# A change to a kernel

A Trainium2 kernel in raw Bass. Each change is traced through the code before it is run; then its result is given, and at the end why.

## The inputs

From the reference program:

~~~python
D_MODEL = 1024
BATCH = 1
SEQ = 512
DEPTH = 1
CTX_LEN = 256
GRID_W = 64
N_HEADS = 16
N_KV_HEADS = 4
GROUP = N_HEADS // N_KV_HEADS
HEAD_DIM = D_MODEL // N_HEADS
ATTN_WIDTH = N_HEADS * HEAD_DIM
KV_WIDTH = N_KV_HEADS * HEAD_DIM
WINDOW = 128
Q_BLOCK = 128
ROPE_BASE = 10000.0
CONV_WIDTH = D_MODEL
CONV_SIZE = 3
N_EXPERTS = 16
EXPERT_FF = D_MODEL
CAPACITY_FACTOR = 2
N_MOD = 6
IN_WIDTH = ATTN_WIDTH + 2 * KV_WIDTH + 3 * CONV_WIDTH + 2 * D_MODEL
EPS = 1e-6
NEG_INF = -1e30
GMLP_WIDTH = 768
GMLP_GROUPS = 4
GMLP_GROUP_DIM = GMLP_WIDTH // GMLP_GROUPS
GMLP_CHUNK = 128
HEAD_DIM_2 = 64
HEADS_PER_GROUP = 4
DILATED_GROUPS = ((128, 1), (512, 4), (2048, 16))
N_ATTN_GROUPS = 3
N_ATTN_HEADS = N_ATTN_GROUPS * HEADS_PER_GROUP
ATTN_WIDTH_2 = N_ATTN_HEADS * HEAD_DIM_2
ATTN_OUT_WIDTH = HEADS_PER_GROUP * HEAD_DIM_2
ATTN_BLOCK = 128
ROPE_THETA = 500000.0
ROT_DIM = HEAD_DIM_2 // 4
N_BRANCHES = 2
D_FF = 2816
CONV_WIDTH_2 = 3
_drawn_inputs = setup_inputs
def setup_inputs(seed=0):
    out = dict(first_inputs(seed))
    for name, value in second_inputs(seed + 1).items():
        if name != "x":
            out[name + "_2"] = value
    return out
def setup_inputs(seed=0):
    import zlib
    import numpy as np
    out = dict(_drawn_inputs(seed))
    spreads = {}
    factors = {'ctx': 3.696,
     'norm1_g': 5.212,
     'attn_sink': 8.0,
     'norm2_g': 6.415,
     'mix_norm_g_2': 4.801,
     'gmlp_norm_g_2': 8.0,
     'ffn_norm_g_2': 11.121,
     'conv_b_2': 31.946,
     'final_norm_g_2': 8.07}
    for name, (base, spread) in spreads.items():
        noise = np.random.default_rng([zlib.crc32(name.encode()), seed]).standard_normal(out[name].shape)
        drawn = base * np.exp(spread * noise) if base else spread * noise
        out[name] = jnp.asarray(drawn.astype(out[name].dtype))
    for name, factor in factors.items():
        out[name] = (out[name] * factor).astype(out[name].dtype)
    return out
~~~

## The kernel

This version passes the check below. Parts that the changes do not touch are left out, as marked.

~~~python
from contextlib import ExitStack
import numpy as np
import concourse.bass as bass
from concourse import mybir
P = 128
T = 512
D = 1024
L = 256
NE = 16
CAP = 64
FF = 2816
F32 = mybir.dt.float32
# ... lines 13 to 39 left out
    def tick(self, key, by=1):
# ... lines 41 to 53 left out
    def wait_ge(self, signal, key):
        if self.counting:
            return
        value = signal.value[key]
        if self.met.get(signal.name, 0) < value:
            self.met[signal.name] = value
            self.e.wait_ge(signal.sem, value)
class Slab:
    def __init__(self, key, sources, nk, cols, slot, place, before, after):
        self.key, self.sources, self.nk, self.cols, self.slot = key, sources, nk, cols, slot
        self.raw = place[:, 0:nk * cols].rearrange("p (k n) -> p k n", n=cols)
        self.flat = place[:, 0:nk * cols]
        self.before, self.after, self.turn = before, after, None
# ... lines 67 to 72 left out
def emit(nc, a, out, top):
# ... lines 74 to 81 left out
    S = {}
    for name in (
# ... lines 84 to 88 left out
        "v_lo v_take v_norm v_put v_soft v_turn v_rope v_conv v_mod v_set v_trig v_route v_gather v_expert "
# ... lines 90 to 92 left out
        S[name] = Signal(name, top.enter_context(nc.semaphore(name)))
    ps = top.enter_context(nc.psum_tensor("ps", [P, 8 * 512], F32))
    def bank(b, lo=0, hi=512):
        return ps[:, b * 512 + lo:b * 512 + hi]
# ... lines 97 to 210 left out
    hls = [[b[:, lo:lo + 512].rearrange("p (i m) -> p i m", m=P) for lo in (0, 512)] for b in (hl, Yh, Yl)]
# ... lines 212 to 264 left out
    hfhv, hflv = chunks(hfh[:, :]), chunks(hfl[:, :])
    as_ = at("as_", 2 * 514, F32, sq + 27648)
    av = as_[:, :].rearrange("p (m t) -> p m t", t=514)
    ac = at("ac", 1024, F32, sq + 28680)
    acv = chunks(ac[:, :])
    otok = at("otok", 4096, F32, sq + 8192)
    ov = otok[:, :].rearrange("p (i d) -> p i d", d=D)
    slabs, splits, last_in, in_ring, last_split = {}, [], {}, [], {}
    w_mod, w_in, w_in2 = a["w_mod"][0], a["w_in"][0], a["w_in_2"][0]
    def rows(w, k0, nk, c0, cols):
        return w[k0 * P:(k0 + nk) * P, c0:c0 + cols].rearrange("(k p) n -> p k n", p=P)
    def slab(key, sources, nk, cols, slot=None, place=None, after=(), split=True):
        if slot is None:
            n = len(in_ring) % 4
            in_ring.append(key)
            slot, place = f"ring{n}", ring[n]
        s = slabs[key] = Slab(key, sources, nk, cols, slot, place, last_in.get(slot), after)
        last_in[slot] = s
# ... lines 283 to 289 stand in the diff
    def piece(key, w, k0, nk, c0, cols=256, split=True, slot=None, place=None):
        slab(key, [(0, cols, rows(w, k0, nk, c0, cols))], nk, cols, slot, place, split=split)
    early = [4, 0, 5, 1, 6, 2, 7, 3]
    early_places = [("md0", md[0]), ("md1", md[1]), ("md2", md[2]), ("ring2", ring[2])]
    piece("k", w_in, 0, 8, 1024)
    for j, n in enumerate(early):
        piece(("mod", n), w_mod, 0, 8, 256 * n, 256, False, *early_places[j % 4])
        if j == 1:
            piece("v", w_in, 0, 8, 1280)
    in_ring.append(None)
    fills = [("q", 0, 0)]
    piece(("q", 0, 0), w_in, 0, 8, 0, P)
    n = 8
    for g in range(4):
        piece(("q", g, 1), w_in, 0, 8, 256 * g + P, P)
        fills.append(("q", g, 1))
        for j in (0, 2, 1):
            piece(("mod", n), w_mod, 0, 8, 256 * n, split=False)
            n += 1
            if j == 1 and g < 3:
                piece(("q", g + 1, 0), w_in, 0, 8, 256 * (g + 1), P)
                fills.append(("q", g + 1, 0))
            piece(("conv", g, j), w_in, 0, 8, 1536 + 1024 * j + 256 * g)
            fills.append(("conv", g, j))
# ... lines 314 to 334 left out
        slot, place, after = turns[(len(slabs) - first) % len(turns)]
# ... lines 336 to 367 left out
        piece(("wo2", n), a["w_out_2"][0], 0, 8, 256 * n)
    for half in range(2):
        o0 = 1408 * half
        for n in range(6):
            w = 256 if n < 5 else 128
            piece(("up", half, n), wup, 0, 8, o0 + 256 * n, w)
            piece(("val", half, n), wup, 0, 8, FF + o0 + 256 * n, w)
        for n in range(4):
            piece(("dn", half, n, 0), wdn, 11 * half, 6, 256 * n)
            piece(("dn", half, n, 1), wdn, 11 * half + 6, 5, 256 * n)
    def after_split(s):
        return splits[s.turn + 1] if s.turn + 1 < len(splits) else None
    where, final = {}, {}
    def hi_lo(s):
        n = s.nk * s.cols
        return [h[:, 0:n].rearrange("p (k n) -> p k n", n=s.cols) for h in s.halves]
    first_second = slabs[("u2", 0)].turn
    def split_free(s):
# ... lines 386 to 391 stand in the diff
        k = 4 * it + (0, 2, 3, 4)[place]
        return upto(4 * it + (2, 3, 4)[place]) - upto(k)
    def tensor(engine):
        pe = Engine(engine)
        free = {b: [] for b in range(8)}
        turn = {"banks": [1, 2, 3], "n": 0}
        used = {}
        def mm(o, l, r, start, stop):
            return pe.e.matmul(o, l, r, start=start, stop=stop, skip_group_check=True)
        def tr(o, i, idn):
            return pe.e.transpose(o, i, idn)
        def hold(b, frees):
            for signal, key in free[b]:
                pe.wait_ge(S[signal], key)
            free[b] = frees
        def take(key, frees):
            b = where[key] = turn["banks"][turn["n"] % len(turn["banks"])]
            turn["n"] += 1
            hold(b, frees)
            return b
        def need(ready):
            for signal, key in ready:
                pe.wait_ge(S[signal], key)
        def steps(keys, hh, hl, N, frees, moving=None):
            parts = [slabs[k] for k in keys]
            nm, tot = parts[0].cols // P, sum(s.nk for s in parts)
            name, base = keys[-1], 0
            if len(parts) > 1:
                for m in range(nm):
                    take((name, m), frees(m))
            for s in parts:
                wh, wl = hi_lo(s)
                for m in range(nm):
                    if len(parts) == 1:
                        take((name, m), frees(m))
# ... lines 427 to 433 stand in the diff
                        mm(o, wh[:, k, c], hl[:, kk, 0:N], False, False)
                        i = mm(o, wl[:, k, c], hh[:, kk, 0:N], False, kk == tot - 1)
                        if kk == tot - 1:
                            i.then_inc(*S["pe_group"].tick((name, m)))
                            final[s.key] = (name, m)
                        elif k == s.nk - 1 and m == nm - 1:
                            i.then_inc(*S["pe_group"].tick((s.key, "used")))
                            final[s.key] = (s.key, "used")
                        if k % 2 or k == s.nk - 1:
                            yield m, k
                base += s.nk
        def lin(*args, behind=None):
            for m, k in steps(*args):
                if behind:
                    behind(m, k)
        def wide(key, hh, hl, N, frees, moving):
            s = slabs[key]
            wh, wl = hi_lo(s)
# ... lines 452 to 458 stand in the diff
                    mm(o, wh[:, k, c], hh[:, k, 0:N], k == 0, False)
                    mm(o, wh[:, k, c], hl[:, k, 0:N], False, False)
                    i = mm(o, wl[:, k, c], hh[:, k, 0:N], False, k == s.nk - 1)
                    if k == s.nk - 1:
                        i.then_inc(*S["pe_group"].tick((key, m)))
                        final[key] = (key, m)
                yield k
        def lin_n(key, hh, hl, toks, frees, moving=None):
            s = slabs[key]
            wh, wl = hi_lo(s)
# ... lines 469 to 475 stand in the diff
                    mm(o, hl[:, k, cols], wh[:, k, :], False, False)
                    i = mm(o, hh[:, k, cols], wl[:, k, :], False, k == s.nk - 1)
                i.then_inc(*S["pe_group"].tick((key, n)))
            final[key] = (key, len(toks) - 1)
        turn["banks"] = [0, 1, 2, 3, 4, 5]
        def turn_vec(key, src, n, frees, ready):
            b = take(key, frees)
            need(ready)
            tr(bank(b, 0, n), src, ident[0:n, 0:n]).then_inc(*S["pe_turn"].tick(key))
        turn_vec("c", crow[0:16, :], 16, [("a_take", ("c", 1))], [("id_in", "id"), ("c_in", "c")])
        turn_vec("vec", vrow[0:96, :], 96, [("v_turn", "vec")], [("vec_in", "vec")])
        def to_t(name, src, ntile, blocks):
            for c in blocks:
                b = take((name, c), [("v_turn" if c % 2 else "a_turn", (name, c))])
                for i in range(ntile):
                    pe.wait_ge(S[f"{name}{i}_in"], (name, i))
                    t = tr(bank(b, i * P, (i + 1) * P), src[:, i, c * P:(c + 1) * P], ident)
                t.then_inc(*S["pe_turn"].tick((name, c)))
# ... lines 494 to 517 left out
        def keys(c):
            for part in range(2):
                for name, th, tl in (("x", Hh, Hl), ("ctx", HCh, HCl)):
# ... lines 521 to 524 left out
                    for m in range(2):
                        w = slice(m * P, (m + 1) * P)
                        o = bank(4, m * L, m * L + L) if name == "ctx" else bank(m)
                        if part == 0:
                            pe.wait_ge(S["a_hi"], ("k", 1))
                            mm(o, kh[:, c, w], th[:, c, :], c == 0 and (name == "x" or m == 0), False)
                            pe.wait_ge(S["v_lo"], ("k", 1))
                            mm(o, kl[:, c, w], th[:, c, :], False, False)
                        else:
                            i = mm(o, kh[:, c, w], tl[:, c, :], False, c == 7)
                            if c == 7:
                                i.then_inc(*S["pe_group"].tick(("ck" if name == "ctx" else "k", m)))
        def values_of(c):
            for name, th, tl, N in (("x", Hh, Hl, T), ("ctx", HCh, HCl, L)):
# ... lines 539 to 541 left out
                for n in range(N // P):
# ... lines 543 to 546 left out
                    pe.wait_ge(S["v_lo"], ("v", 1))
                    mm(o, th[:, c, w], vl[:, c, :], False, False)
                    i = mm(o, tl[:, c, w], vh[:, c, :], False, c == 7)
                    if c == 7:
                        i.then_inc(*S["pe_group"].tick(("cv" if name == "ctx" else "v", n)))
        to_t("x", xtok, 4, range(8))
        mod_raw(0)
        norms("x", diag[:, 256:768])
        to_t("ctx", ctok, 2, range(4))
        mod_sum(0)
        to_t("ctx", ctok, 2, range(4, 8))
        mod_raw(1)
        turn_vec("vec2", vrow2[0:112, :], 112, [("v_turn", "vec2")], [("vec2_in", "vec2")])
        norms("ctx", diag[:, 0:256])
        mod_sum(1)
        keys(0)
        for c in (1, 3, 5):
            mod_raw(c + 1)
            keys(c)
            mod_sum(c + 1)
            mod_raw(c + 2)
            values_of(c // 2)
# ... lines 569 to 575 stand in the diff
        for _ in steps([("q", 0, 0)], Hh, Hl, T, lambda m: [("v_rope", (("q", 0, 0), "cos"))]):
# ... lines 577 to 583 stand in the diff
                frees = lambda m: [("v_rope", (key, "cos"))]
            else:
                frees = lambda m: [("a_take" if key[2] == 0 else "v_conv", (key, m))]
            return steps([key], Hh, Hl, T, frees)
        def scores(g, n):
            b, jj = n % 4, n // 4
            lo, hi = max(0, b - 1) * P, min(4, b + 2) * P
            W = hi - lo
            for i in range(2):
                idx = 2 * jj + i
                w0, c0 = (4 * 512, 3 * 512 + 256) if i else (3 * 512 - W, 3 * 512)
                S0, S1 = ps[:, w0:w0 + W], ps[:, c0:c0 + 256]
                qa = Q[:, idx, b * P:(b + 1) * P]
                pe.wait_ge(S["a_rope"], ("q", g, jj))
                pe.wait_ge(S["v_rope"], ("q", g, jj))
                if i == 0:
                    hold("scores", [("a_soft", (g, n, 1))])
                mm(S0, qa, Kh[:, g, lo:hi], True, False)
                mm(S0, qa, Kl[:, g, lo:hi], False, False)
# ... lines 603 to 623 left out
        def values(g, n):
            b = n % 4
            lo = max(0, b - 1)
            nch = min(4, b + 2) - lo
# ... lines 628 to 630 left out
            for c in range(nt):
                vv = Vx[:, lo + c, g * 64:(g + 1) * 64] if c < nch else Vc[:, c - nch, g * 64:(g + 1) * 64]
# ... lines 633 to 637 left out
        def mod_sums(n):
            pe.wait_ge(S["v_mod"], (n, 7))
            hold(5, [("v_mod", (n, "out"))])
            for h in range(2):
                o = acc2[:, n % 2 * 256 + h * P:n % 2 * 256 + (h + 1) * P]
                i = mm(bank(5, 256 + h, 257 + h), o, onesrow[:, 0:1], True, True)
            i.then_inc(*S["pe_mod"].tick((n, "sum")))
        free["scores"] = free[2] + free[3] + free[4]
        def beside():
            for key in fills[1:]:
# ... lines 648 to 651 left out
        turn["banks"] = [0, 1]
        scored = turned = None
        for it in range(32):
            g, n = it // 8, it % 8
            scores(g, n)
            for _ in range(paced(it, 0)):
                next(more)
            if turned:
                values(*turned)
            for _ in range(paced(it, 1)):
                next(more)
            turned = scored
            if turned:
                turn_p(*turned)
            if it % 2 == 0 and it >= 2:
                mod_sums(8 + it // 2 - 1)
            scored = (g, n)
            for _ in range(paced(it, 2)):
# ... lines 670 to 679 stand in the diff
            for n in range(4):
                lin([(gate, n)], Hh, Hl, T, lambda m: [("a_take", ((gate, n), m))])
                lin([(proj, n)], yh, yl, T, lambda m: [("v_take", ((proj, n), m))], lambda k: [("v_put", (part, k))])
        pe.wait_ge(S["router_in"], "router")
        pe.wait_ge(S["v_mod"], (23, "out"))
        hold(5, [("v_route", "dlb")])
        for k in range(8):
            i = mm(ps[0:16, 5 * 512:5 * 512 + 1], wrv[:, k, :], sh2[:, k:k + 1], k == 0, k == 7)
        i.then_inc(*S["pe_route"].tick("bias"))
        pe.wait_ge(S["v_route"], "dlb")
        hold(7, [("v_route", "lg"), ("a_norm", ("x1", "root"))])
        mm(bank(7, 64, 80), onesrow[0:16, 0:P], dlb, True, True).then_inc(*S["pe_route"].tick("bias2"))
        pe.wait_ge(S["v_route"], "both")
        hold(6, [("v_route", "bothp"), ("v_route", "lg0")])
        for r in range(2):
            for half in range(2):
                i = mm(ps[64 * half:64 * half + 64, 6 * 512 + 128 + 8 * r:6 * 512 + 136 + 8 * r], ident[:, r:P:2],
                       both[:, half:16:2], True, True)
        i.then_inc(*S["pe_route"].tick("bothp"))
        turn["banks"] = [0, 1, 2, 3]
# ... lines 700 to 749 left out
        def gather(q):
            pe.wait_ge(S["v_gather"], ("G", q))
            for c in range(8):
                b = take(("xe", q, c), [("a_gather", ("xe", q, c, 1))])
                pe.wait_ge(S["v_gather" if q or c > 1 else "g_gather"], ("lo", q, c))
# ... lines 755 to 815 left out
        turn["banks"] = [5, 6]
# ... lines 817 to 864 left out
        turn["banks"], turn["n"] = [5, 6], 0
# ... lines 866 to 869 left out
        turn["banks"], turn["n"] = [2, 3, 4, 7, 1, 5, 6], 0
# ... lines 871 to 883 left out
        turn["banks"], turn["n"] = [0, 1, 2, 3, 4, 5, 6, 7], 0
# ... lines 885 to 904 left out
        turn["banks"] = [0, 1]
# ... lines 906 to 987 left out
        turn["banks"] = [0, 1, 2, 3, 4, 5, 6, 7]
        lin(["bb"], ybhv, yblv, T, lambda m: [("v_take", ("bb", m))], lambda k: [("v_put", ("yb", k, 3))])
        turn["banks"] = [0, 1, 2, 3, 4, 5, 6]
# ... lines 991 to 1013 left out
        for half in range(2):
# ... lines 1015 to 1019 left out
            if half:
                turn["banks"], turn["n"] = [0, 1, 2], 0
# ... lines 1022 to 1036 left out
    def scalar(engine):
# ... lines 1038 to 1049 left out
        def hi(s):
            if s is None or s.key in split:
                return
            split.add(s.key)
            wh = s.halves[0]
            n = s.nk * s.cols
            for h in range(2):
                c = slice(h * n // 2, (h + 1) * n // 2)
                ac_.wait_ge(S[s.slot], s.key)
                if s.turn > 2:
                    ac_.wait_ge(S[split_free(s)[0]], split_free(s)[1])
                act(wh[:, c], s.flat[:, c], ACT.Copy).then_inc(*S["a_hi"].tick((s.key, h)))
        def ahead(key):
            s = slabs[key]
            hi(s)
            if after_split(s) is not slabs["u2", 0]:
                hi(after_split(s))
# ... lines 1067 to 1103 left out
        hi(slabs["k"])
# ... lines 1105 to 1114 left out
        for c in range(8):
# ... lines 1116 to 1119 left out
            if c == 1:
                hi(slabs["v"])
        hi(slabs["q", 0, 0])
# ... lines 1123 to 1129 left out
        ac_.wait_ge(S["pe_group"], ("ck", 1))
        act(cs, bank(4), ACT.Copy).then_inc(*S["a_take"].tick("ck"))
        ac_.wait_ge(S["a_take"], "ck")
        act(ct[:, :], cs, ACT.Copy).then_inc(*S["a_rope"].tick(("ck", "t")))
        twice("ck", 0, cs[:, 0:L], KCh)
        twice("ck", 1, cs[:, L:2 * L], KCh)
# ... lines 1136 to 1143 left out
            if key != ("q", 0, 0):
                ac_.wait_ge(S["v_rope"], ("q", g - (m == 0), 1 - m))
            act(tbr[:, :], u, ACT.Copy, scale=0.125).then_inc(*S["a_rope"].tick((key, "t")))
            for par in range(2):
                if g:
                    ac_.wait_ge(S["pe_score"], (g - 1, 4 * m + 3, 1))
                i = act(Q[0:64, 2 * m + par, :], u[64 * par:64 * par + 64, :], ACT.Copy, scale=0.125)
            i.then_inc(*S["a_rope"].tick(key))
        def fill(key):
            s = slabs[key]
            for m in range(s.cols // P):
                for kk in range(4):
                    if kk == 0 and owed:
                        query_hi(owed.pop())
                    if kk == 3 and key[0] == "q":
                        owed.append(key)
                    if kk == 3 and key[0] == "conv" and key[2] == 0:
                        ac_.wait_ge(S["pe_group"], (key, m))
# ... lines 1162 to 1168 stand in the diff
            W = P * (min(4, n % 4 + 2) - max(0, n % 4 - 1))
            it = 8 * g + n
            for i in range(2):
                h, k = 4 * g + 2 * (n // 4) + i, 8 * (n % 2) + i
                nm, su, es = (small[:, b + k:b + k + 1] for b in (16, 32, 48))
                lo = 3 * 512 + 256 if i else 3 * 512 - W
                ac_.wait_ge(S["v_soft"], (g, n, "nm", i))
                act(es, sink[:, h:h + 1], ACT.Exp, bias=nm)
                if it > 1:
                    ac_.wait_ge(S["pe_turn"], turned_last((it - 2) // 8, (it - 2) % 8))
                else:
                    ac_.wait_ge(S["v_rope"], ("k", 1))
                act(pbuf[n % 2][:, i, 0:W + 256], ps[:, lo:lo + W + 256], ACT.Exp, bias=nm, accum=su).then_inc(
                    *S["a_soft"].tick((g, n, i)))
        def turn_p(g, n):
            b = n % 4
            nt = min(4, b + 2) - max(0, b - 1) + 2
            for c0 in range(0, nt, 2):
                w = (min(nt, c0 + 2) - c0) * 256
                ac_.wait_ge(S["pe_turn"], (g, n, c0))
                if g or n:
                    it = 8 * g + n - 1
                    ac_.wait_ge(S["pe_value"], (it // 8, it % 8))
                else:
                    ac_.wait_ge(S["v_rope"], ("ck", 1))
                act(M[:, 2560 + c0 * 256:2560 + c0 * 256 + w], bank(6 + (c0 // 2) % 2, 0, w), ACT.Copy).then_inc(
                    *S["a_turn"].tick((g, n, c0)))
        def values(g, n):
            ac_.wait_ge(S["pe_value"], (g, n))
            act(oT[:, 2 * g + n // 4, n % 4 * P:(n % 4 + 1) * P], bank(5, 0, P), ACT.Copy).then_inc(
# ... lines 1199 to 1206 stand in the diff
                yield from fill(key)
        more = beside()
        for _ in range(early_units):
            next(more)
        scored = turned = None
        for it in range(32):
            g, n = it // 8, it % 8
            soft(g, n)
            for _ in range(paced(it, 0)):
                next(more)
            if turned:
                values(*turned)
            for _ in range(paced(it, 1)):
                next(more)
            turned = scored
            if turned:
                turn_p(*turned)
            scored = (g, n)
# ... lines 1225 to 1245 left out
        def split_m(c):
            ac_.wait_ge(S["pe_group"], final.get(("ga", 3)))
# ... lines 1248 to 1252 left out
        for c in range(8):
            ac_.wait_ge(S["pe_group"], final.get(("pc", 3)))
# ... lines 1255 to 1285 left out
        def turn_x(c):
            ac_.wait_ge(S["pe_turn"], ("ht", c))
            ac_.wait_ge(S["pe_group"], final.get(("pa", 3)))
# ... lines 1289 to 1309 left out
        def hi_part(q, c):
# ... lines 1311 to 1317 left out
            act(gathered(q, c)[0], htv[:, :, c * P:(c + 1) * P], ACT.Copy).then_inc(*S["a_gather"].tick(("hi", q, c)))
# ... lines 1319 to 1374 left out
        hi(slabs["u2", 0])
# ... lines 1376 to 1380 left out
        hi(slabs["u2", 1])
# ... lines 1382 to 1426 left out
        free_at = [("pe_group", final.get(("b0", 3))), ("v_take", (("b0", 3), 1)), ("m_out", "m")]
# ... lines 1428 to 1445 left out
                ac_.wait_ge(S["pe_score"], (0, 3, 1, 2))
            for i in range(2):
                r = slice(64 * i, 64 * i + 64)
                if m:
                    for half in (slice(0, 64), slice(64, 128)):
                        t = act(k2hv[half, g, i, :], u[r, :], ACT.Copy)
                else:
                    t = act(q2v[0:64, g, i, :], u[r, :], ACT.Copy, scale=0.125)
            t.then_inc(*S["a_rope"].tick((jj, g, m)))
        def fill2(key):
            s = slabs[key]
            for m in range(2):
                for kk in range(4):
                    if kk == 3 and key[0] == "g1":
                        c = 2 * key[1] + m
                        ac_.wait_ge(S["v_take"], (key, m))
                        act(sg1[:, c, :], sg1[:, c, :], ACT.Sigmoid).then_inc(*S["a_take"].tick((key, m)))
                    if kk == 0 and owed:
# ... lines 1464 to 1470 stand in the diff
            for i in range(2):
                n = 6 * (r % 2) + i
                nm, su = small[:, 98 + n:99 + n], small[:, 100 + n:101 + n]
                ac_.wait_ge(S["v_soft"], (jj, r, "nm", i, 2))
                if jj or r > 1:
                    k = 4 * jj + r - 2
                    ac_.wait_ge(S["pe_turn"], (k // 4, k % 4, 4, 2))
                act(ppv[r % 2][:, i, :], ps[:, 1792:2560] if i else ps[:, 1024:1792], ACT.Exp, bias=nm, accum=su).then_inc(
                    *S["a_soft"].tick((jj, r, i, 2)))
        def turn2(jj, r):
            for c0 in (0, 2, 4):
                ac_.wait_ge(S["pe_turn"], (jj, r, c0, 2))
                if jj or r:
                    k = 4 * jj + r - 1
                    ac_.wait_ge(S["pe_value"], (k // 4, k % 4, 2))
                act(pT2[:, c0 * 256:c0 * 256 + 512], bank(6 + (c0 // 2) % 2), ACT.Copy).then_inc(
                    *S["a_turn"].tick((jj, r, c0, 2)))
        def values2(jj, r):
# ... lines 1489 to 1524 left out
        hi(slabs["bb"])
        values2(*turned)
        turn2(*scored)
        hi(slabs["wo2", 0])
# ... lines 1529 to 1532 left out
        def first_half():
            for i in (0, 2):
                ac_.wait_ge(S["pe_turn"], ("out", 0, i))
                ac_.wait_ge(S["pe_group"], final.get(("val", 1, 5)))
# ... lines 1537 to 1544 left out
        for n in range(4):
            ahead(("wo2", n))
            for c in (2 * n, 2 * n + 1):
                put_scaled("x3", c, [("v_take", ("x3", c)), ("pe_group", final.get(("g1", 3)))], ffng)
# ... lines 1549 to 1554 left out
        for half in range(2):
            for n in range(6):
# ... lines 1557 to 1563 left out
                for m in range(2 if n < 5 else 1):
                    ac_.wait_ge(S["v_take"], (("val", half, n), m))
                    ac_.wait_ge(S["pe_group"], final.get(("dn", 0, 3, 1) if half else ("wo2", 3)))
# ... lines 1567 to 1593 left out
    def vector(engine):
# ... lines 1595 to 1607 left out
        def lo_half(s):
            if s is None or split.get(s.key) == 2:
                return
            h = split.get(s.key, 0)
            split[s.key] = h + 1
            wh, wl = s.halves
            n = s.nk * s.cols
            c = slice(h * n // 2, (h + 1) * n // 2)
            v.wait_ge(S["a_hi"], (s.key, h))
            tt(wl[:, c], s.flat[:, c], wh[:, c].bitcast(F32), ALU.subtract).then_inc(*S["v_lo"].tick((s.key, h)))
        def lo(s):
            lo_half(s)
            lo_half(s)
        def ahead(key):
            s = slabs[key]
            lo(s)
            if after_split(s) is not slabs["u2", 0]:
                lo(after_split(s))
# ... lines 1626 to 1683 left out
        lo(slabs["k"])
# ... lines 1685 to 1692 left out
        for c in range(0, 8, 2):
# ... lines 1694 to 1701 left out
            if c < 6:
                mod_row(c + 2)
                if c == 0:
                    lo(slabs["v"])
# ... lines 1706 to 1709 left out
        def rotate(group, key, b, u, before):
# ... lines 1711 to 1714 left out
            v.e.stream_shuffle(u[:, 512:1024], b, half_turn).then_inc(*S["v_rope"].tick((key, "turn")))
            tt(u[:, 0:512], b, cos, ALU.mult).then_inc(*S["v_rope"].tick((key, "cos")))
        def twice_lo(key, m, src, t, dst):
            v.wait_ge(S["a_rope"], ("ck", "t") if key == "ck" else (key, m, "t"))
# ... lines 1719 to 1723 left out
        lo(slabs["q", 0, 0])
        for m in range(2):
            rotate(("k", m), ("k", m), bank(m), kr[m], [("v_put", ("x", 7))])
            S["v_rope"].value["k", m, "cos"] = S["v_rope"].value[("k", m), "cos"]
        for m in range(2):
            twice_lo("ck", m, cs[:, m * L:m * L + L], ct[:, m * L:m * L + L], KCl)
        twice_lo("k", 0, kr[0][:, 0:512], kt[:, 0:T], Kl)
        def query_lo(key):
            _, g, m = key
            v.wait_ge(S["a_rope"], (key, "t"))
            if g:
                v.wait_ge(S["pe_score"], (g - 1, 4 * m + 3, 1))
            for par in range(2):
                r = slice(64 * par, 64 * par + 64)
                i = stt(Q[64:128, 2 * m + par, :], tb2[r, 0:512], 0.125, tbr[r, :].bitcast(F32), ALU.mult, ALU.subtract)
            i.then_inc(*S["v_rope"].tick(key))
        def fill(key):
            s = slabs[key]
# ... lines 1742 to 1747 stand in the diff
                        rotate((key, m), key, b, tb2, last)
                        owed.append(key)
                    if kk == 3 and key[0] == "conv":
                        c = 2 * key[1] + m
                        y = yf[:, c, :]
                        v.wait_ge(S["pe_group"], (key, m))
                        if key[2] == 2:
                            v.wait_ge(S["a_take"], (("conv", key[1], 0), m))
                            v.wait_ge(S["g_set"], "ends")
                            if c:
                                v.wait_ge(S["v_conv"], ("z", c - 1))
                            tt(z[:, 1:513], b, us[:, m, :], ALU.mult).then_inc(*S["v_conv"].tick((key, m)))
                            v.wait_ge(S["v_conv"], (key, m))
                            v.wait_ge(S["x_out"], "x")
                            ts1(y, z[:, 0:512], cw[:, c:c + 1], ALU.mult).then_inc(*S["v_conv"].tick(("z0", c)))
                            v.wait_ge(S["v_conv"], ("z0", c))
                            stt(y, z[:, 1:513], cw[:, 8 + c:9 + c], y, ALU.mult, ALU.add).then_inc(
                                *S["v_conv"].tick(("z1", c)))
                            v.wait_ge(S["v_conv"], ("z1", c))
                            stt(y, z[:, 2:514], cw[:, 16 + c:17 + c], y, ALU.mult, ALU.add).then_inc(
                                *S["v_conv"].tick(("z", c)))
                        if key[2] == 1:
                            v.wait_ge(S["v_conv"], ("z", c))
                            tt(y, y, b, ALU.mult).then_inc(*S["v_conv"].tick((key, m)))
# ... lines 1772 to 1779 stand in the diff
                s = slabs["mod", n]
                o = acc2[:, n % 2 * 256:n % 2 * 256 + 256]
                for k in range(8):
                    v.wait_ge(S[s.slot], s.key)
                    if k == 0:
                        v.wait_ge(S["a_take"], ("c", 0))
                        if n > 9:
                            v.wait_ge(S["pe_mod"], (n - 2, "sum"))
                        else:
                            v.wait_ge(S["v_turn"], "vec2")
                        ts1(o, s.raw[:, 0, :], cTv[:, 0, 0:1], ALU.mult).then_inc(*S["v_mod"].tick((n, 0)))
                    else:
                        v.wait_ge(S["v_mod"], (n, k - 1))
                        stt(o, s.raw[:, k, :], cTv[:, k, 0:1], o, ALU.mult, ALU.add).then_inc(*S["v_mod"].tick((n, k)))
                    if k % 2:
                        yield
        def mod_sums(n):
            v.wait_ge(S["pe_mod"], (n, "sum"))
            tt(modv[:, 2 * n:2 * n + 2, 0], bank(5, 256, 258), bmod[:, 2 * n:2 * n + 2], ALU.add).then_inc(
                *S["v_mod"].tick((n, "out")))
        def soft(g, n):
            W = P * (min(4, n % 4 + 2) - max(0, n % 4 - 1))
            it = 8 * g + n
            for i in range(2):
                k = 8 * (n % 2) + i
                lo = 3 * 512 + 256 if i else 3 * 512 - W
# ... lines 1806 to 1808 left out
                v.e.reduce_max(small[:, k:k + 1], ps[:, lo:lo + W + 256], axis=AX.X).then_inc(
                    *S["v_soft"].tick((g, n, "max", i)))
            for i in range(2):
                h, k = 4 * g + 2 * (n // 4) + i, 8 * (n % 2) + i
                v.wait_ge(S["sink_in"], "sink")
                v.wait_ge(S["v_soft"], (g, n, "max", i))
                ts(small[:, 16 + k:17 + k], small[:, k:k + 1], sink[:, h:h + 1], -1.0, ALU.max, ALU.mult).then_inc(
                    *S["v_soft"].tick((g, n, "nm", i)))
        def normalise(g, n):
            W = P * (min(4, n % 4 + 2) - max(0, n % 4 - 1))
            for i in range(2):
                k = 8 * (n % 2) + i
                su, es = small[:, 32 + k:33 + k], small[:, 48 + k:49 + k]
                v.wait_ge(S["a_soft"], (g, n, i))
                tt(su, su, es, ALU.add).then_inc(*S["v_soft"].tick((g, n, "sum", i)))
                v.wait_ge(S["v_soft"], (g, n, "sum", i))
                v.e.reciprocal(su, su).then_inc(*S["v_soft"].tick((g, n, "inv", i)))
                v.wait_ge(S["v_soft"], (g, n, "inv", i))
                p = pbuf[n % 2][:, i, 0:W + 256]
                ts1(p, p, su, ALU.mult).then_inc(*S["v_soft"].tick((g, n, "p", i)))
# ... lines 1829 to 1834 stand in the diff
            v.wait_ge(S["pe_group"], ("v", 2 * n + 1))
# ... lines 1836 to 1842 stand in the diff
            for key in fills[1:]:
                for _ in fill(key):
                    if n % 2 == 0:
                        next(mods, None)
                    n += 1
                    yield
            for _ in mods:
                pass
        more = beside()
        for _ in range(early_units):
            next(more)
        for it in range(32):
            g, n = it // 8, it % 8
            soft(g, n)
            for _ in range(paced(it, 0)):
                next(more)
            normalise(g, n)
            for _ in range(paced(it, 1)):
                next(more)
            if it % 2 == 0 and it >= 2:
                mod_sums(8 + it // 2 - 1)
            for _ in range(paced(it, 2)):
# ... lines 1865 to 1871 stand in the diff
        for c in range(8):
            left("y", c, yf, yh, yl)
        for n in range(4):
            ahead(("gc", n))
            ahead(("pc", n))
            for m in range(2):
                c = 2 * n + m
                v.wait_ge(S["pe_group"], (("pc", n), m))
                v.wait_ge(S["a_take"], (("gc", n), m))
# ... lines 1881 to 1886 stand in the diff
            left("o", c, oT, yh, yl)
        def trig():
            def chain(i, key):
                i.then_inc(*S["v_trig"].tick(key))
                v.wait_ge(S["v_trig"], key)
            v.wait_ge(S["pos_in"], "pos")
            chain(cp(ang, posi), 0)
            chain(ts1(ang, ang, cst[:, C_FREQ:C_FREQ + 1], ALU.mult), 1)
            yield
            chain(ts1(tn, ang, TWO_PI_INV, ALU.mult), 2)
            yield
            chain(ts1(tn, tn, MAGIC, ALU.add), 3)
            yield
            chain(ts1(tn, tn, MAGIC, ALU.subtract), 4)
            yield
            chain(ts(nh, tn, 1.0 / 2048, MAGIC, ALU.mult, ALU.add), 5)
            yield
            chain(ts(nh, nh, MAGIC, 2048.0, ALU.subtract, ALU.mult), 6)
# ... lines 1905 to 1999 left out
        def lo_part(q, c):
            v.wait_ge(S["a_gather"], ("hi", q, c))
            hi_, lo_ = gathered(q, c)
            tt(lo_, htv[:, :, c * P:(c + 1) * P], hi_, ALU.subtract).then_inc(*S["v_gather"].tick(("lo", q, c)))
# ... lines 2004 to 2087 left out
        lo_half(slabs["u2", 0])
        left_scaled("f", 0, gg)
        for c in range(2, 8):
            next(back)
            left_scaled("f", c - 1, gg)
            if c == 3:
                lo_half(slabs["u2", 0])
        left_scaled("f", 7, gg)
        lo(slabs["u2", 1])
# ... lines 2097 to 2189 left out
        v.wait_ge(S["pe_group"], final.get(("b0", 3)))
        cp(idb2[:, :], ident).then_inc(*S["v_set"].tick("idb2"))
        for n in range(3):
            ahead(("av", n))
        turn8 = list(range(8, 16)) + list(range(8)) + list(range(16, 32))
        def rope_lo(jj, g, m):
            u = tb[:, 512:1024]
            v.wait_ge(S["a_rope"], (jj, g, m, "t"))
            v.wait_ge(S["m_out"], "m")
            if jj:
                v.wait_ge(S["pe_score"], (0, 3, 1, 2))
            for i in range(2):
                r = slice(64 * i, 64 * i + 64)
                if m:
                    for half in (slice(0, 64), slice(64, 128)):
                        t = tt(k2lv[half, g, i, :], u[r, :], tbr2[r, :].bitcast(F32), ALU.subtract)
                else:
                    t = stt(q2v[64:128, g, i, :], u[r, :], 0.125, tbr2[r, :].bitcast(F32), ALU.mult, ALU.subtract)
            t.then_inc(*S["v_rope"].tick((jj, g, m)))
        def fill2(key):
            s = slabs[key]
# ... lines 2211 to 2216 stand in the diff
                        if (jj, g, m) != (0, 0, 0):
                            last = (jj, g, m - 1) if m else (jj, g - 1, 1) if g else (jj - 1, 2, 1)
                            v.wait_ge(S["a_rope"], last)
                            v.wait_ge(S["v_rope"], last)
                        v.wait_ge(S["v_trig"], "cos2")
                        v.e.stream_shuffle(tb[:, 0:512], b, turn8).then_inc(*S["v_rope"].tick((jj, g, m, "turn")))
                        tt(tb[:, 512:1024], b, cos, ALU.mult).then_inc(*S["v_rope"].tick((jj, g, m, "cos")))
                        owed.append((jj, g, m))
                    if kk == 3 and key[0] == "g1":
                        c = 2 * key[1] + m
                        v.wait_ge(S["pe_group"], (key, m))
                        v.wait_ge(S["x_out2"], "x")
# ... lines 2229 to 2236 stand in the diff
                n = 6 * (r % 2) + i
                v.wait_ge(S["pe_score"], (jj, r, 1, 2))
                v.e.reduce_max(small[:, 96 + n:97 + n], ps[:, 1792:2560] if i else ps[:, 1024:1792], axis=AX.X).then_inc(
                    *S["v_soft"].tick((jj, r, "max", i, 2)))
            for i in range(2):
                n = 6 * (r % 2) + i
                v.wait_ge(S["v_soft"], (jj, r, "max", i, 2))
                if jj or r > 1:
                    k = 4 * jj + r - 2
                    v.wait_ge(S["pe_turn"], (k // 4, k % 4, 4, 2))
                ts1(small[:, 98 + n:99 + n], small[:, 96 + n:97 + n], -1.0, ALU.mult).then_inc(
                    *S["v_soft"].tick((jj, r, "nm", i, 2)))
        def normalise2(jj, r):
            for i in range(2):
                n = 6 * (r % 2) + i
                su, p = small[:, 100 + n:101 + n], ppv[r % 2][:, i, :]
                v.wait_ge(S["a_soft"], (jj, r, i, 2))
                v.e.reciprocal(su, su).then_inc(*S["v_soft"].tick((jj, r, "inv", i, 2)))
# ... lines 2255 to 2291 left out
        lo(slabs["bb"])
        values2(*turned)
        lo(slabs["wo2", 0])
# ... lines 2295 to 2315 left out
        lo(slabs["up", 0, 0])
        lo(slabs["val", 0, 0])
# ... lines 2318 to 2321 left out
        def first_half():
            for i in (1, 3):
                v.wait_ge(S["pe_turn"], ("out", 0, i))
                v.wait_ge(S["pe_group"], final.get(("val", 1, 5)))
# ... lines 2326 to 2388 left out
    def gpsimd(engine):
# ... lines 2390 to 2401 left out
        def turned(key, u):
            g_.wait_ge(S["v_rope"], (key, "turn"))
# ... lines 2404 to 2412 left out
        for key in fills:
            if key[0] == "q":
                turned(key, tb2)
        for c in range(2):
            g_.wait_ge(S["a_gather"], ("hi", 0, c))
            hi_, lo_ = gathered(0, c)
            tt(lo_, htv[:, :, c * P:(c + 1) * P], hi_, ALU.subtract).then_inc(*S["g_gather"].tick(("lo", 0, c)))
# ... lines 2420 to 2425 left out
        g_.wait_ge(S["pe_group"], final.get(("b0", 3)))
        g_.e.dma_start(mk2[:, :], a["const_c"]).then_inc(*S["mask2_in"].tick("mask2", 16))
        for jj in range(2):
            for g in range(3):
                for m in range(2):
                    w, u = tb[:, 0:512], tb[:, 512:1024]
                    g_.wait_ge(S["v_rope"], (jj, g, m, "turn"))
# ... lines 2433 to 2441 left out
        g_.wait_ge(S["pe_group"], final.get(("wo2", 3)))
# ... lines 2443 to 2464 left out
    def over(s):
        if s.turn is not None:
            return "v_lo", (s.key, 1)
# ... lines 2468 to 2538 left out
~~~

## The check

Each version is built for the chip and then run in the instruction-level simulator with its race detector on. The run must end, and the outputs must be finite and agree with the reference within bounds. A version can fail by a data race, a semaphore race, a deadlock, NaN or inf, wrong values, a read of memory that it has not written, or a refusal by the build. The simulator fills memory that was never written with NaN and refuses most reads of bytes that still belong to an earlier tile.

## Change 1, to the kernel above

~~~diff
--- before.py
+++ after.py
@@ -283,7 +283,7 @@
         if split:
             s.turn = len(splits)
             splits.append(s)
-            into = "x" if key == ("q", 0, 0) else s.turn % 2
+            into = "x" if key == ("q", 0, 0) else s.turn if s.turn < 2 else (s.turn + 1) % 2
             s.halves = wsx if into == "x" else (wsq if ("u2", 0) in slabs else wsp)[into]
             s.last = last_split.get(into)
             last_split[into] = s
@@ -386,6 +386,8 @@
         if s.turn in (first_second, first_second + 1):
             return "pe_down", ("d", 15, 3)
         return "pe_group", final.get(s.last.key)
+    def half_of(s, k):
+        return 0 if 2 * (k + 1) <= s.nk else 1
     early_units, units = 4, 4 * 7 + 8 * 12
     def paced(it, place):
         upto = lambda k: (units - early_units) * k // 128
@@ -427,7 +429,7 @@
                     o = bank(where[name, m], 0, N)
                     for k in range(s.nk):
                         c, kk = slice(m * P, (m + 1) * P), base + k
-                        pe.wait_ge(S["v_lo"], (s.key, 1))
+                        pe.wait_ge(S["v_lo"], (s.key, half_of(s, k)))
                         if moving:
                             need(moving(kk))
                         mm(o, wh[:, k, c], hh[:, kk, 0:N], kk == 0, False)
@@ -452,7 +454,7 @@
             for m in range(s.cols // P):
                 take((key, m), frees(m))
             for k in range(s.nk):
-                pe.wait_ge(S["v_lo"], (key, 2 * k // s.nk))
+                pe.wait_ge(S["v_lo"], (key, half_of(s, k)))
                 need(moving(k))
                 for m in range(s.cols // P):
                     c, o = slice(m * P, (m + 1) * P), bank(where[key, m], 0, N)
@@ -469,7 +471,7 @@
             for n, cols in enumerate(toks):
                 o = bank(take((key, n), frees(n)), 0, s.cols)
                 for k in range(s.nk):
-                    pe.wait_ge(S["v_lo"], (key, 1))
+                    pe.wait_ge(S["v_lo"], (key, half_of(s, k)))
                     if moving:
                         need(moving(k))
                     mm(o, hh[:, k, cols], wh[:, k, :], k == 0, False)
@@ -569,7 +571,7 @@
             mod_sum(c + 2)
             keys(c + 1)
         keys(7)
-        final["k"] = ("k", 1)
+        final["k"] = ("ck", 1)
         free[0], free[1] = [("v_rope", ("k", 0, "cos"))], [("v_rope", ("k", 1, "cos"))]
         free[4] = [("a_take", "ck")]
         turn["banks"] = [6, 7]
@@ -577,7 +579,7 @@
             pass
         for c in range(3, 8):
             values_of(c)
-        final["v"] = ("v", 3)
+        final["v"] = ("cv", 1)
         free[2], free[3], free[5] = [("v_take", ("v", 0))], [("v_take", ("v", 1))], [("v_take", "cv")]
         def fill(key):
             if key[0] == "q":
@@ -670,10 +672,10 @@
                 next(more)
         for _ in more:
             pass
-        mod_sums(23)
         values(*turned)
         turn_p(*scored)
         values(*scored)
+        mod_sums(23)
         free[2] = free[3] = free[4] = free["scores"]
         turn["banks"] = [0, 1, 2, 3, 4, 5, 6]
         for gate, proj, part in (("gc", "pc", "y"), ("ga", "pa", "o")):
@@ -1162,7 +1164,7 @@
                         if key[1]:
                             ac_.wait_ge(S["v_conv"], (("conv", key[1] - 1, 2), m))
                         act(us[:, m, :], bank(where.get((key, m), 0)), ACT.Copy).then_inc(*S["a_take"].tick((key, m)))
-                    if m == 0 and kk == 1 and key != fills[0]:
+                    if m == 0 and kk == 0 and key != fills[0]:
                         hi(after_split(s))
                     yield
         def soft(g, n):
@@ -1199,8 +1201,8 @@
                 *S["a_value"].tick((g, n)))
         for _ in fill(fills[0]):
             pass
+        hi(slabs["q", 0, 1])
         query_hi(owed.pop())
-        hi(slabs["q", 0, 1])
         hi(slabs["conv", 0, 0])
         def beside():
             for key in fills[1:]:
@@ -1464,7 +1466,7 @@
                         rope_hi(*owed.pop())
                     if kk == 3 and key[0] == "qk":
                         owed.append((key[1], key[2], m))
-                    if m == 0 and kk == 1:
+                    if m == 0 and kk == 0:
                         hi(after_split(s))
                     yield
         def soft2(jj, r):
@@ -1742,6 +1744,8 @@
             for m in range(s.cols // P):
                 b = bank(where.get((key, m), 0))
                 for kk in range(4):
+                    if m == 0 and kk in (1, 2) and key != fills[0]:
+                        lo_half(after_split(s))
                     if kk == 3 and key[0] == "q":
                         i = queries.index(key)
                         last = [("a_rope", queries[i - 1]), ("v_rope", queries[i - 1])] if i else [("v_put", ("ctx", 7, "n"))]
@@ -1772,8 +1776,6 @@
                             S["v_conv"].value["y", c] = S["v_conv"].total
                     if kk == 1 and owed:
                         query_lo(owed.pop())
-                    if m == 0 and kk in (2, 3) and key != fills[0]:
-                        lo_half(after_split(s))
                     yield
         def mod_beside():
             for n in range(8, 24):
@@ -1829,6 +1831,7 @@
         queries = [k for k in fills if k[0] == "q"]
         for _ in fill(fills[0]):
             pass
+        lo(slabs["q", 0, 1])
         twice_lo("k", 1, kr[1][:, 0:512], kt[:, T:2 * T], Kl)
         query_lo(owed.pop())
         for n in range(2):
@@ -1836,7 +1839,6 @@
             cp(Vx[:, 2 * n:2 * n + 2, :], bank(2 + n)).then_inc(*S["v_take"].tick(("v", n)))
         v.wait_ge(S["pe_group"], ("cv", 1))
         cp(Vc[:, :, :], bank(5)).then_inc(*S["v_take"].tick("cv"))
-        lo(slabs["q", 0, 1])
         lo(slabs["conv", 0, 0])
         def beside():
             mods, n = mod_beside(), 0
@@ -1865,7 +1867,6 @@
                 next(more)
         for _ in more:
             pass
-        mod_sums(23)
         def left(name, c, o, h, low):
             v.wait_ge(S["a_put"], (name, c))
             tt(low[:, c, :], o[:, c, :], h[:, c, :].bitcast(F32), ALU.subtract).then_inc(*S["v_put"].tick((name, c)))
@@ -1881,6 +1882,8 @@
                 v.wait_ge(S["pe_value"], (3, 7))
                 tt(Mv[:, c, :], bank(where.get((("pc", n), m), 0)), sg[:, m, :], ALU.mult).then_inc(
                     *S["v_take"].tick((("pc", n), m)))
+            if n == 0:
+                mod_sums(23)
         v.wait_ge(S["v_mod"], (23, "out"))
         stt(gA2[:, :], modv[:, 32:40, 0], 1.0, n2g, ALU.add, ALU.mult).then_inc(*S["v_mod"].tick("scale2"))
         for c in range(8):
@@ -2211,6 +2214,8 @@
             for m in range(2):
                 b = bank(where.get((key, m), 0))
                 for kk in range(4):
+                    if m == 0 and kk in (1, 2):
+                        lo_half(after_split(s))
                     if kk == 3 and key[0] == "qk":
                         _, jj, g = key
                         v.wait_ge(S["pe_group"], (key, m))
@@ -2229,8 +2234,6 @@
                         tt(sg1[:, c, :], b, row, ALU.mult).then_inc(*S["v_take"].tick((key, m)))
                     if kk == 1 and owed:
                         rope_lo(*owed.pop())
-                    if m == 0 and kk in (2, 3):
-                        lo_half(after_split(s))
                     yield
         def soft2(jj, r):
             for i in range(2):
~~~

### Trace

1. Hunks in order.
- Slab halves: turns 0 and 1 keep halves 0 and 1. `("q",0,0)` (turn 2) keeps `"x"`. From turn 3 the half is `(turn+1)%2`.
- New `half_of(s,k)`.
- `steps`, `wide` and `lin_n` wait on `v_lo (key, half_of)`.
- `final["k"]` becomes `("ck",1)` and `final["v"]` becomes `("cv",1)`.
- Tensor `mod_sums(23)` goes after the last `values` (bank 5, `free[5]`).
- Scalar `fill` and `fill2`: `hi(after_split)` at kk 0.
- Scalar: `hi(q,0,1)` before `query_hi`.
- Vector `fill` and `fill2`: `lo_half` at kk 1 and 2, before the body.
- Vector: `lo(q,0,1)` earlier.
- Vector `mod_sums(23)` goes from before `left("y")` to after pc slab n=0.

2. Halves. Split order is k=0, v=1, q00=2, q01=3, conv00=4. q01 now takes half 0 with `last` = k, and conv00 takes half 1 with `last` = v. Is k's last reader covered? `keys(7)`, part 1, runs x and then ctx, and the final increment is `("ck",1)`. `values_of(7)` ends with ctx n=1, which is `("cv",1)`. TensorE matmuls complete in program order by the Trainium skill's TensorE page, so both new keys cover all reads. `hi` waits on them through `split_free`, since 3 > 2. The later parity swap also puts `("u2",0)` in the other `wsq` half. Both of the first two second-part slabs wait for `("d",15,3)`. What else aliases `wsq` is in lines left out.

3. `half_of`. The split point is element nk*cols/2.
- nk=8: k 0..3 give 0, and 4(k+1) style rounding does not arise; k=3 gives 8<=8.
- nk=6: k 0..2 give 0.
- nk=5, cols 256: the split is at 640, inside k=2. k=1 gives 4<=5, half 0; k=2 gives 6>5, half 1.

Each read lies in finished bytes. `lo_half` itself waits for `a_hi (key,h)`, so `wh` is covered too.

4. Start of the query fills. Scalar `hi(q01)` waits for ring0's load (earlier occupant k, already split) and for `("ck",1)`. Vector `lo(q01)` waits for `a_hi` of q01, which scalar issues after its `fill(fills[0])`. That fill waits for nothing later on vector. Scalar `hi(conv00)` waits for `("cv",1)`, and PE's `values_of(3..7)` needs only work already issued. No cycle here.

5. Earlier `lo_half` against the ring: could vector wait for a slab whose ring place is freed by a later mod on vector? Fill units: q01 0-3, conv00 4-11, conv02 12-19, q10 20-23, conv01 24-31. Mod 8+j runs in units 8j to 8j+6.
- First: conv02 is split at unit 5, and its ring0 occupant was q01.
- Next: q10 at 13, behind mod10, whose ring1 needs mod8 (unit 6).
- Then: conv01 at 21, whose ring3 needs mod9 (unit 14).
- Middle: conv11 at 53 needs mod13 (unit 46).

All of these are met, and splitting a slab earlier only frees ring places earlier. For the opposite direction, a mod load late in the fills against an earlier slab's split, the move shortens the wait and cannot introduce it. The load loop itself is left out.

6. Scalar `hi` at kk 0 of slab s waits for `final` of slab s-1, whose last PE unit precedes. Of the splits, PE needs for that only `v_lo` of s-1, split one slab earlier. `fill2` has the same shape.

7. Tensor `mod_sums(23)`. It does `pe.wait_ge(S["v_mod"], (n, 7))`, then `hold(5, [("v_mod", (n, "out"))])`. Mod 23's last products are issued by vector's `for _ in mods: pass` at the end of its generator, before everything moved, so the first wait is met. The hold waits for whatever `values(3,7)` left for bank 5 and then leaves `free[5] = [("v_mod",(23,"out"))]`. In the old order `values` touched bank 5 afterwards; now nothing does before `turn["banks"] = [0, 1, 2, 3, 4, 5, 6]`. So the next `take` that lands on bank 5 waits for vector's `(23,"out")`.

8. When does vector issue that? In the pc loop, with n=0, for m=0 and m=1: `v.wait_ge(S["pe_group"], (("pc", n), m))`. Only after both does `if n == 0: mod_sums(23)` run. PE must therefore finish gc0 m0, gc0 m1, pc0 m0 and pc0 m1, four takes, without landing on bank 5.

9. Count `turn["n"]`, which is not reset before this place in printed lines:
- `turn_vec` c, vec: 2.
- `to_t` x: 8, making 10.
- `to_t` ctx: 4+4, making 18.
- `turn_vec` vec2: 19.
- q00 (128 columns): 20.
- `fills[1:]`: 7 q slabs with one take each and 12 conv slabs with two, 31, making 51.

`scores`, `values`, `turn_p` and `mod_sums` are printed with fixed banks or read as such by scalar (`bank(5,0,P)`, `bank(6 + ...)`). `norms`, `mod_raw` and `mod_sum` are left out. `mod_raw` and `mod_sum` run between `keys` calls while keys and values occupy banks 0 to 5, which are exactly the take list then, so rotating takes there would destroy open groups. `norms` is likewise not visible; its later relative uses `hold(7, ...)`.

10. With 51: gc0 m0 is 51%7=2, bank 2. gc0 m1 is bank 3. pc0 m0 is bank 4. pc0 m1 is 54%7=5, bank 5. `steps` with one part calls `take((name, m), frees(m))` before m=1's matmuls, and `hold` does `pe.wait_ge(S["v_mod"], (23,"out"))`. No earlier PE wait has met this value.

11. The cycle: PE stops before pc0 m=1, waiting for `v_mod (23,"out")`. Vector waits for `pe_group (("pc",0),1)`, which only that stopped group increments, and its `mod_sums(23)` is behind that wait. Would another engine tick `(23,"out")`? Only vector's `mod_sums` does. In the old order vector issued it before `left("y")`, ahead of the pc waits.

12. Remaining place: bank 5's last scalar read against the new mod sum. `hold(5)` takes what `values(3,7)` left; that line is not printed, but the `a_value` tick is its natural partner. Nothing fires before step 11's stop.

13. Weighing: the split changes, halves and `final` keys close. The moved `mod_sums(23)` leaves a wait on bank 5 that PE should meet at its fourth take, before vector can satisfy it. That is certain on every schedule if the hidden helpers take no rotating bank, or if their count still puts the start at 2 to 5 modulo 7. Lesser doubts are the `wsq` aliasing after the parity swap. The forecast is a deadlock between the tensor and vector queues.

Verdict before the run: it deadlocks (chance of passing: 14 in 100).

### Result

The version deadlocked.

~~~text
DeadlockException: Deadlock detected!
simulate(): machine quiescent with 51 timeline(s) still parked — deadlock:
  core 0 I-1542: parked on SemWait { wait: SyncWait { sync_type: semaphore, id: 143, ant_name: Some("pe_group"), wait_mode: sem_ge_imm, wait_value: Some(44), wait_reg: None }, receive_overhead_ns: 8 }
  core 0 I-258: parked on SemWait { wait: SyncWait { sync_type: semaphore, id: 167, ant_name: Some("v_lo"), wait_mode: sem_ge_imm, wait_value: Some(50), wait_reg: None }, receive_overhead_ns: 0 }
  core 0 I-4125: parked on SemWait { wait: SyncWait { sync_type: semaphore, id: 154, ant_name: Some("a_hi"), wait_mode: sem_ge_imm, wait_value: Some(49), wait_reg: None }, receive_overhead_ns: 7 }
  core 0 I-6124: parked on SemWait { wait: SyncWait { sync_type: semaphore, id: 164, ant_name: Some("a_gather"), wait_mode: sem_ge_imm, wait_value: Some(1), wait_reg: None }, receive_overhead_ns: 35 }
[cut]
~~~

## Trying a fix

Steps 8 to 11 found it; step 10's count is off. `pe_group` 44 is `(("gc",0),1)`, so bank 5 likely falls in gc0. I-4125's `a_hi` 49 and I-258's `v_lo` 50 belong to gc1: vector stops in `ahead(("pc",0))`. `mod_sums(23)` must precede the loop.

~~~diff
--- before.py
+++ after.py
@@ -1873,4 +1873,5 @@
         for c in range(8):
             left("y", c, yf, yh, yl)
+        mod_sums(23)
         for n in range(4):
             ahead(("gc", n))
@@ -1883,6 +1884,4 @@
                 tt(Mv[:, c, :], bank(where.get((("pc", n), m), 0)), sg[:, m, :], ALU.mult).then_inc(
                     *S["v_take"].tick((("pc", n), m)))
-            if n == 0:
-                mod_sums(23)
         v.wait_ge(S["v_mod"], (23, "out"))
         stt(gA2[:, :], modv[:, 32:40, 0], 1.0, n2g, ALU.add, ALU.mult).then_inc(*S["v_mod"].tick("scale2"))
~~~

The failing run took vector past every `left("y", c)`, so the new place is reached. There it waits only for the tensor queue's `mod_sums(23)`, which precedes gc0 and needs no later vector work, and its tick then frees bank 5. The tensor queue keeps its later sum. What remains is a hidden race: an alias of `acc2` in left-out lines, or of `wsq` after the parity swap. Passing is more likely than not. Chance of passing: 72 in 100.

The patched version passed the check.

The two runs bear out the cycle and its cure, though the printed messages do not show the tensor queue's own wait on `v_mod`; the patched version was not run on a chip. Vector's sum gives up its place behind the first pc slab but stays behind `left("y", c)`. "`mod_sums(23)` must precede the loop" is too strong: between `ahead(("gc", 0))` and `ahead(("pc", 0))` would likely do too. That `a_hi` 49 and `v_lo` 50 "belong to gc1" rests on left-out lines.

## Why change 1 failed

A bank's next `take` waits for the signal left in `free`, so the engine that raises the signal must reach it without waiting for work behind that take. This comes from the code: in-order queues, and `(23,"out")` ticked by vector alone. Before the change, vector issued `mod_sums(23)` ahead of `left("y")` and of both `ahead` calls. A chip would hang too (not run).

The trace in hindsight. The forecast was right. Steps 7 and 8 decided it and hold: bank 5's next taker waits for `(23,"out")`, and vector ticks that only after pc0.

Step 10, "pc0 m1 is 54%7=5, bank 5", is false: the awaited `pe_group` count never came, so bank 5 fell at gc0 m1 or earlier. The 51 printed takes are correct, but left-out lines must have moved the count; two more takes would give gc0 m1 = 54%7=5.

Step 11, "PE stops before pc0 m=1", is false: it stops by gc0 m1. "Vector waits for `pe_group` (("pc",0),1)" is also false: vector most likely stands earlier, in `ahead(("pc", 0))`.

Step 13, "at its fourth take", is false: the second at the latest. Its "a deadlock between the tensor and vector queues" leaves out scalar, whose `hi` of the slab after pc0 is likely the link; step 8 passed over that lookahead.

Steps 9 and 12 rested on left-out lines. The patched version passes with the new halves, `half_of` and `final` keys, which settles the `wsq` doubt for the check.

To carry over. When a PSUM bank's release is moved later on one queue, follow the bank rotation to its next taker, and check that the releasing engine can reach its signal without waiting, even through a third engine's `hi`/`lo` lookahead, for work behind that take.
